# Rescheduling the first output gate's log-sigmoid in the attention pairs and the value eviction in the HGRN2 heads, on ScalarE and VectorE

A Trainium2 kernel in raw Bass, reviewed for correctness before it was run.

## The reference

~~~python
import jax, jax.numpy as jnp
from jax import lax
import numpy as np
D_MODEL = 1024
BATCH = 1
SEQ = 512
DEPTH = 1
CHUNK = 64
EPS = 1e-6
GMLP_BLOCK = 128
GMLP_GROUPS = 4
GMLP_GROUP_DIM = 128
GMLP_WIDTH = GMLP_GROUPS * GMLP_GROUP_DIM
HG_HEADS = 8
HG_DK = 128
HG_DV = D_MODEL // HG_HEADS
HG_WIDTH = HG_HEADS * HG_DK
HG_VWIDTH = HG_HEADS * HG_DV
N_BRANCH = 2
D_FF = 4 * D_MODEL
IN_SPLITS = (GMLP_WIDTH, GMLP_WIDTH, HG_WIDTH, HG_WIDTH, HG_VWIDTH, HG_VWIDTH, D_MODEL, D_MODEL)
IN_COLS = sum(IN_SPLITS)
def rmsnorm(x, g):
    xf = x.astype(jnp.float32)
    y = xf * lax.rsqrt(jnp.mean(xf * xf, axis=-1, keepdims=True) + EPS)
    return (y * g.astype(jnp.float32)).astype(x.dtype)
def layernorm(x, g, b):
    xf = x.astype(jnp.float32)
    mu = jnp.mean(xf, axis=-1, keepdims=True)
    xc = xf - mu
    y = xc * lax.rsqrt(jnp.mean(xc * xc, axis=-1, keepdims=True) + EPS)
    return (y * g.astype(jnp.float32) + b.astype(jnp.float32)).astype(x.dtype)
def chunk_causal_mask(n):
    c = jnp.arange(n) // CHUNK
    return c[None, :] <= c[:, None]
def gmlp_branch(zu, zv, ln_g, ln_b, w_s, b_s):
    B, S, _ = zu.shape
    nb = S // GMLP_BLOCK
    u = jax.nn.gelu(zu, approximate=False)
    v = layernorm(jax.nn.gelu(zv, approximate=False), ln_g, ln_b)
    v = v.reshape(B, nb, GMLP_BLOCK, GMLP_GROUPS, GMLP_GROUP_DIM)
    w = jnp.where(chunk_causal_mask(GMLP_BLOCK)[None], w_s, 0).astype(v.dtype)
    mixed = jnp.einsum('gqp,bnpgc->bnqgc', w, v) + b_s.T.astype(v.dtype)[None, None, :, :, None]
    return u * mixed.reshape(B, S, GMLP_WIDTH)
def hgrn2_lower_bounds(lb_param):
    p = jax.nn.softmax(lb_param.astype(jnp.float32), axis=0)
    return jnp.cumsum(p, axis=0) - p[0]
def hgrn2_chunkwise(q, k, v, log_f):
    B, S, H, DK = q.shape
    DV = v.shape[-1]
    nc = S // CHUNK
    def to_chunks(t):
        return t.reshape(B, nc, CHUNK, H, t.shape[-1]).transpose(1, 0, 3, 2, 4)
    tri = jnp.tril(jnp.ones((CHUNK, CHUNK), dtype=bool))[:, :, None]
    def step(state, inp):
        qb, kb, vb, gb = inp
        cum = jnp.cumsum(gb, axis=2)
        o_inter = jnp.einsum('bhtk,bhkv->bhtv', qb * jnp.exp(cum), state)
        rel = cum[:, :, :, None, :] - cum[:, :, None, :, :]
        decay = jnp.exp(jnp.where(tri, rel, -jnp.inf))
        scores = jnp.einsum('bhtk,bhsk,bhtsk->bhts', qb, kb, decay)
        o_intra = jnp.einsum('bhts,bhsv->bhtv', scores, vb)
        last = cum[:, :, -1:, :]
        k_dec = kb * jnp.exp(last - cum)
        state = state * jnp.exp(last[:, :, 0, :])[..., None] + jnp.einsum('bhsk,bhsv->bhkv', k_dec, vb)
        return state, o_inter + o_intra
    state0 = jnp.zeros((B, H, DK, DV), jnp.float32)
    _, out = lax.scan(step, state0, (to_chunks(q), to_chunks(k), to_chunks(v), to_chunks(log_f)))
    return out.transpose(1, 0, 3, 2, 4).reshape(B, S, H, DV)
def hgrn2_branch(zq, zf, zi, zo, lb, layer_idx, norm_g):
    B, S, _ = zq.shape
    dt = zq.dtype
    zf32 = zf.astype(jnp.float32)
    if layer_idx == 0:
        log_f = jax.nn.log_sigmoid(zf32)
        k = jax.nn.sigmoid(-zf32)
    else:
        f = lb[None, None, :] + (1.0 - lb[None, None, :]) * jax.nn.sigmoid(zf32)
        log_f = jnp.log(f)
        k = 1.0 - f
    q = jax.nn.silu(zq.astype(jnp.float32))
    heads = lambda t, d: t.reshape(B, S, HG_HEADS, d)
    o = hgrn2_chunkwise(heads(q, HG_DK), heads(k, HG_DK),
                        heads(zi.astype(jnp.float32), HG_DV), heads(log_f, HG_DK))
    o = rmsnorm(o, norm_g) * jax.nn.silu(heads(zo.astype(jnp.float32), HG_DV))
    return o.reshape(B, S, HG_VWIDTH).astype(dt)
def first_inputs(seed: int = 0) -> dict:
    key = jax.random.key(seed)
    ks = jax.random.split(key, 16)
    n = jax.random.normal
    f32 = jnp.float32
    return {
        "x": n(ks[0], (BATCH, SEQ, D_MODEL), f32),
        "w_in": n(ks[1], (DEPTH, D_MODEL, IN_COLS), f32) * D_MODEL ** -0.5,
        "gmlp_ln_g": 1.0 + 0.05 * n(ks[2], (DEPTH, GMLP_WIDTH), f32),
        "gmlp_ln_b": 0.02 * n(ks[3], (DEPTH, GMLP_WIDTH), f32),
        "gmlp_ws": n(ks[4], (DEPTH, GMLP_GROUPS, GMLP_BLOCK, GMLP_BLOCK), f32) * GMLP_BLOCK ** -0.5,
        "gmlp_bs": 1.0 + 0.05 * n(ks[5], (DEPTH, GMLP_GROUPS, GMLP_BLOCK), f32),
        "w_up_a": n(ks[6], (DEPTH, GMLP_WIDTH, D_MODEL), f32) * GMLP_WIDTH ** -0.5,
        "hg_lb": 0.5 * n(ks[7], (DEPTH, HG_WIDTH), f32),
        "hg_norm_g": 1.0 + 0.05 * n(ks[8], (DEPTH, HG_DV), f32),
        "w_up_b": n(ks[9], (DEPTH, HG_VWIDTH, D_MODEL), f32) * HG_VWIDTH ** -0.5,
        "w_out": n(ks[10], (DEPTH, D_MODEL, D_MODEL), f32) * D_MODEL ** -0.5,
        "norm_mix": 1.0 + 0.05 * n(ks[11], (DEPTH, D_MODEL), f32),
        "norm_ffn": 1.0 + 0.05 * n(ks[12], (DEPTH, D_MODEL), f32),
        "w_ff1": n(ks[13], (DEPTH, D_MODEL, D_FF), f32) * D_MODEL ** -0.5,
        "w_ff2": n(ks[14], (DEPTH, D_FF, D_MODEL), f32) * (0.5 * D_FF ** -0.5),
        "final_norm": 1.0 + 0.05 * n(ks[15], (D_MODEL,), f32),
    }
def first_block(x, w_in, gmlp_ln_g, gmlp_ln_b, gmlp_ws, gmlp_bs, w_up_a, hg_lb, hg_norm_g,
              w_up_b, w_out, norm_mix, norm_ffn, w_ff1, w_ff2, final_norm):
    split_points = [int(s) for s in np.cumsum(IN_SPLITS)[:-1]]
    lower_bounds = hgrn2_lower_bounds(hg_lb)
    for l in range(DEPTH):
        h = rmsnorm(x, norm_mix[l])
        proj = h @ w_in[l]
        zu, zv, zq, zf, zi, zo, g_a, g_b = jnp.split(proj, split_points, axis=-1)
        y_a = gmlp_branch(zu, zv, gmlp_ln_g[l], gmlp_ln_b[l], gmlp_ws[l], gmlp_bs[l]) @ w_up_a[l]
        y_b = hgrn2_branch(zq, zf, zi, zo, lower_bounds[l], l, hg_norm_g[l]) @ w_up_b[l]
        mix = jax.nn.sigmoid(g_a) * y_a + jax.nn.sigmoid(g_b) * y_b
        x = x + mix @ w_out[l]
        h = rmsnorm(x, norm_ffn[l])
        x = x + jnp.square(jax.nn.relu(h @ w_ff1[l])) @ w_ff2[l]
    return rmsnorm(x, final_norm)
DEPTH_2 = 2
N_A = DEPTH_2 // 2
N_B = DEPTH_2 - N_A
N_HEADS = 16
HEAD_DIM = D_MODEL // N_HEADS
CONV_W = 3
D_FF_2 = 2816
Q_BLOCK = 128
def rmsnorm_2(x, g):
    xf = x.astype(jnp.float32)
    y = xf * lax.rsqrt(jnp.mean(xf * xf, axis=-1, keepdims=True) + EPS)
    return (y * g).astype(x.dtype)
def causal_dwconv(u, w):
    width = w.shape[0]
    s = u.shape[1]
    up = jnp.pad(u, ((0, 0), (width - 1, 0), (0, 0)))
    return sum(up[:, i:i + s] * w[i] for i in range(width))
def short_conv_mixer(xn, w_in, conv_w, w_out):
    proj = xn @ w_in
    b, c, h = jnp.split(proj, 3, axis=-1)
    u = causal_dwconv(c * h, conv_w)
    return (b * u) @ w_out
def conv_ffn(xn, w_up, conv_w, w_down):
    up = xn @ w_up
    a, g = jnp.split(up, 2, axis=-1)
    a = causal_dwconv(a, conv_w)
    return (jax.nn.silu(a) * g) @ w_down
def forgetting_attention(q, k, v, c):
    bsz, nh, s_len, hd = q.shape
    nb = s_len // Q_BLOCK
    scale = hd ** -0.5
    qb = q.reshape(bsz, nh, nb, Q_BLOCK, hd).transpose(2, 0, 1, 3, 4)
    cb = c.reshape(bsz, nh, nb, Q_BLOCK).transpose(2, 0, 1, 3)
    kpos = jnp.arange(s_len)
    def one_block(args):
        q_i, c_i, i = args
        s = jnp.einsum('bhqd,bhkd->bhqk', q_i, k, preferred_element_type=jnp.float32) * scale
        s = s + c_i[..., None] - c[:, :, None, :]
        qpos = i * Q_BLOCK + jnp.arange(Q_BLOCK)
        s = jnp.where(kpos[None, :] <= qpos[:, None], s, -jnp.inf)
        p = jax.nn.softmax(s, axis=-1)
        return jnp.einsum('bhqk,bhkd->bhqd', p.astype(v.dtype), v)
    o = lax.map(one_block, (qb, cb, jnp.arange(nb)))
    return o.transpose(1, 0, 3, 2, 4).reshape(bsz, s_len, nh * hd)
def second_inputs(seed: int = 0) -> dict:
    key = jax.random.key(seed)
    ks = jax.random.split(key, 17)
    f32 = jnp.float32
    out_scale = (2 * DEPTH_2) ** -0.5
    def nrm(k, shape, scale):
        return jax.random.normal(k, shape, f32) * scale
    def gain(k, shape):
        return 1.0 + 0.02 * jax.random.normal(k, shape, f32)
    x = nrm(ks[0], (BATCH, SEQ, D_MODEL), 1.0)
    attn_norm = gain(ks[1], (DEPTH_2, D_MODEL))
    ffn_norm = gain(ks[2], (DEPTH_2, D_MODEL))
    a_w_in = nrm(ks[3], (N_A, D_MODEL, 3 * D_MODEL), D_MODEL ** -0.5)
    a_conv = nrm(ks[4], (N_A, CONV_W, D_MODEL), CONV_W ** -0.5)
    a_w_out = nrm(ks[5], (N_A, D_MODEL, D_MODEL), out_scale * D_MODEL ** -0.5)
    kv_norm = gain(ks[6], (D_MODEL,))
    w_kvf = jnp.concatenate([
        nrm(ks[7], (D_MODEL, 2 * D_MODEL), D_MODEL ** -0.5),
        nrm(ks[8], (D_MODEL, N_HEADS), 0.1 * D_MODEL ** -0.5),
    ], axis=1)
    b_f = jax.random.uniform(ks[9], (N_HEADS,), f32, 1.0, 6.0)
    k_norm = gain(ks[10], (HEAD_DIM,))
    b_w_qg = nrm(ks[11], (N_B, D_MODEL, 2 * D_MODEL), D_MODEL ** -0.5)
    q_norm = gain(ks[12], (N_B, HEAD_DIM))
    b_w_out = nrm(ks[13], (N_B, D_MODEL, D_MODEL), out_scale * D_MODEL ** -0.5)
    ffn_w_up = nrm(ks[14], (DEPTH_2, D_MODEL, 2 * D_FF_2), D_MODEL ** -0.5)
    ffn_conv = nrm(ks[15], (DEPTH_2, CONV_W, D_FF_2), CONV_W ** -0.5)
    ffn_w_down = nrm(ks[16], (DEPTH_2, D_FF_2, D_MODEL), out_scale * D_FF_2 ** -0.5)
    return {"x": x, "attn_norm": attn_norm, "ffn_norm": ffn_norm,
            "a_w_in": a_w_in, "a_conv": a_conv, "a_w_out": a_w_out,
            "kv_norm": kv_norm, "w_kvf": w_kvf, "b_f": b_f, "k_norm": k_norm,
            "b_w_qg": b_w_qg, "q_norm": q_norm, "b_w_out": b_w_out,
            "ffn_w_up": ffn_w_up, "ffn_conv": ffn_conv, "ffn_w_down": ffn_w_down}
def second_block(x, attn_norm, ffn_norm, a_w_in, a_conv, a_w_out, kv_norm, w_kvf, b_f,
              k_norm, b_w_qg, q_norm, b_w_out, ffn_w_up, ffn_conv, ffn_w_down):
    bsz, s_len, d = x.shape
    k = v = c = None
    for l in range(DEPTH_2):
        if l < N_A:
            xn = rmsnorm_2(x, attn_norm[l])
            x = x + short_conv_mixer(xn, a_w_in[l], a_conv[l], a_w_out[l])
        else:
            if l == N_A:
                h = rmsnorm_2(x, kv_norm)
                kvf = h @ w_kvf
                k_s = kvf[..., :d].reshape(bsz, s_len, N_HEADS, HEAD_DIM)
                v_s = kvf[..., d:2 * d].reshape(bsz, s_len, N_HEADS, HEAD_DIM)
                f_logit = (kvf[..., 2 * d:] + b_f).astype(jnp.float32)
                k = rmsnorm_2(k_s, k_norm).transpose(0, 2, 1, 3)
                v = v_s.transpose(0, 2, 1, 3)
                c = jnp.cumsum(jax.nn.log_sigmoid(f_logit), axis=1).transpose(0, 2, 1)
            j = l - N_A
            xn = rmsnorm_2(x, attn_norm[l])
            qg = xn @ b_w_qg[j]
            q = rmsnorm_2(qg[..., :d].reshape(bsz, s_len, N_HEADS, HEAD_DIM), q_norm[j])
            q = q.transpose(0, 2, 1, 3)
            o = forgetting_attention(q, k, v, c)
            o = o * jax.nn.sigmoid(qg[..., d:])
            x = x + o @ b_w_out[j]
        xn = rmsnorm_2(x, ffn_norm[l])
        x = x + conv_ffn(xn, ffn_w_up[l], ffn_conv[l], ffn_w_down[l])
    return x
def setup_inputs(seed=0):
    out = dict(first_inputs(seed))
    for name, value in second_inputs(seed + 1).items():
        if name != "x":
            out[name + "_2"] = value
    return out
def reference(
    x, w_in, gmlp_ln_g, gmlp_ln_b, gmlp_ws, gmlp_bs, w_up_a, hg_lb, hg_norm_g, w_up_b, w_out,
    norm_mix, norm_ffn, w_ff1, w_ff2, final_norm, attn_norm_2, ffn_norm_2, a_w_in_2, a_conv_2,
    a_w_out_2, kv_norm_2, w_kvf_2, b_f_2, k_norm_2, b_w_qg_2, q_norm_2, b_w_out_2, ffn_w_up_2,
    ffn_conv_2, ffn_w_down_2,
):
    x = first_block(
        x, w_in, gmlp_ln_g, gmlp_ln_b, gmlp_ws, gmlp_bs, w_up_a, hg_lb, hg_norm_g, w_up_b,
        w_out, norm_mix, norm_ffn, w_ff1, w_ff2, final_norm,
    )
    return second_block(
        x, attn_norm_2, ffn_norm_2, a_w_in_2, a_conv_2, a_w_out_2, kv_norm_2, w_kvf_2, b_f_2,
        k_norm_2, b_w_qg_2, q_norm_2, b_w_out_2, ffn_w_up_2, ffn_conv_2, ffn_w_down_2,
    )
_drawn_inputs = setup_inputs
def setup_inputs(seed=0):
    import zlib
    import numpy as np
    out = dict(_drawn_inputs(seed))
    spreads = {}
    factors = {'gmlp_ln_g': 3.265,
     'gmlp_ln_b': 8.0,
     'gmlp_bs': 2.757,
     'hg_norm_g': 2.942,
     'attn_norm_2': 3.383,
     'ffn_norm_2': 5.384,
     'kv_norm_2': 28.985,
     'k_norm_2': 31.997,
     'q_norm_2': 27.439}
    for name, (base, spread) in spreads.items():
        noise = np.random.default_rng([zlib.crc32(name.encode()), seed]).standard_normal(out[name].shape)
        drawn = base * np.exp(spread * noise) if base else spread * noise
        out[name] = __import__('jax').numpy.asarray(drawn.astype(out[name].dtype))
    for name, factor in factors.items():
        out[name] = (out[name] * factor).astype(out[name].dtype)
    return out
~~~

## The kernel before

This version passed the check below.

Parts that the change does not touch are left out, as marked.

~~~python
from contextlib import ExitStack, contextmanager
import numpy as np
import concourse.bass as bass
from concourse import mybir
P = 128
SEQ = 512
D = 1024
DT = D // P
GROUPS = 4
HEADS_H = 8
D_FF1 = 4 * D
FF1_CHUNKS = D_FF1 // D
D_FF2 = 2816
FF2_TILES = D_FF2 // P
FF2_CHUNKS = (8, 8, 6)
HEADS_A = 16
HEAD_DIM = 64
EPS = 1e-6
BLK = SEQ // P
HALVES = (64, 32, 16, 8, 4, 2, 1)
LEVELS = len(HALVES)
NEG = -1e30
EXP_AND_LOG = 6
ARENA = 17328
RING = 3
FEED = 2
FILL = [[("ga" if _i < DT else "gb", _i % DT) for _i in (2 * _h, 2 * _h + 1)] for _h in range(HEADS_H)]
ORDER = [("zv", i) for i in range(GROUPS)] + [("zu", i) for i in range(GROUPS)]
# ... lines 29 to 31 left out
for _name, _n in [("upb", 8), ("out1", 8), ("ff1", 64), ("conv_b", 8), ("conv_ch", 16), ("out2", 8),
                  ("ffn_0", 68), ("k", 8), ("f", 1), ("v", 4), ("qg", 1), ("v", 8), ("qg", 16), ("out3", 8), ("ffn_1", 68)]:
    ORDER += [(_name, i) for i in range(_n) if (_name, i) not in ORDER]
AT = {key: i for i, key in enumerate(ORDER)}
START = {name: i for (name, n), i in AT.items() if n == 0}
N_PANELS = len(ORDER)
LEVEL_GROUPS = ((0, 1), (2, 3), (4, 5), (6,))
GROUPS_L = len(LEVEL_GROUPS)
CONST_COLS, LATE_COLS, PARAM_COLS = {}, {}, {}
# ... lines 41 to 45 left out
N_CONST = _at
LATE = _at = CONST_COLS["reset"][0]
# ... lines 48 to 50 left out
N_LATE = _at - LATE
# ... lines 52 to 58 left out
N_PARAM = _at
# ... lines 60 to 63 left out
class Steps:
    def __init__(self, eng, sem):
        self.eng, self.sem, self.n = eng, sem, 0
    def done(self, ins):
        ins.then_inc(self.sem, 1)
        self.n += 1
        return ins
    def wait(self):
        self.eng.wait_ge(self.sem, self.n)
def build(nc, xT, panels, const, late, param, rows, ws, outT):
    F, R, BF = mybir.dt.float32, mybir.dt.float32r, mybir.dt.bfloat16
    ALU, AX = mybir.AluOpType, mybir.AxisListType
    ACT = mybir.ActivationFunctionType
    ctx = ExitStack()
    with ctx:
        def sb(name, shape, dt=F):
            return ctx.enter_context(nc.sbuf_tensor(name, shape, dt))
        def sem(name):
            return ctx.enter_context(nc.semaphore(name))
# ... lines 83 to 90 left out
        A, B = (a_hi, a_lo), (b_hi, b_lo)
# ... lines 92 to 152 left out
        OFF_P = [0, 128, 384, 768]
        OFF_T = [0, 5 * P, 8 * P, 4 * P]
# ... lines 155 to 158 left out
        logit, logit_a, log_c = (prob_t[:, 0, 0:SEQ], prob_t[:, 0, SEQ:2 * SEQ], prob_t[:, 1, 0:SEQ])
        gate, gate_l = squares, sum_sq
        forget = gm_hi[:, 0, :]
        halves_r, ones_r, sq_hi, sq_lo = gm_hi[:, 1, 0:P], gm_hi[:, 1, P:2 * P], gm_hi[:, 2, :], gm_hi[:, 3, :]
        ps = ctx.enter_context(nc.psum_tensor("ps", [P, 8, SEQ], F))
# ... lines 164 to 184 left out
        f_log, f_k, k_done, q_log, q_arg, q_sig, q_done, o_log, o_arg, o_sig, o_gate = (sem(n) for n in (
            "f_log", "f_k", "k_done", "q_log", "q_arg", "q_sig", "q_done", "o_log", "o_arg", "o_sig", "o_gate"))
        turned_v, turned_k, diag_made, copied_v, copied_k = (sem(n) for n in (
            "turned_v", "turned_k", "diag_made", "copied_v", "copied_k"))
        level_made, level_taken, kv_made, states_done = (sem(n) for n in (
            "level_made", "level_taken", "kv_made", "states_done"))
# ... lines 191 to 201 left out
        halves_made, sq_high, sq_low = sem("halves_made"), sem("sq_high"), sem("sq_low")
        q_squared, q_normed, gate_log, gate_arg, gate_done = (sem(n) for n in (
            "q_squared", "q_normed", "gate_log", "gate_arg", "gate_done"))
        S = START
        V_BANKS = ((2, 3, 4, 5), (6, 7, 2, 3))
# ... lines 207 to 217 left out
        SCORES = {(0, 3): (2, 0), (0, 2): (3, 0), (0, 0): (3, 384), (0, 1): (4, 0),
                  (1, 3): (5, 0), (1, 2): (6, 0), (1, 0): (6, 384), (1, 1): (7, 0)}
        SCORE_ORDER = [(side, b) for b in (3, 2, 0, 1) for side in (0, 1)]
        SOFTMAX_ORDER = [(side, b) for side in (0, 1) for b in (3, 2, 0, 1)]
        SCORES_BEFORE = (1, 5, 5, 7, 7, 7, 7, 8)
        MAXIMA_BEFORE = (1, 3, 3, 4, 5, 7, 7, 8)
        TURNED = [(2, [(0, 0, 0)]), (3, [(0, 3, 0), (0, 1, P)]), (5, [(1, 0, 0)]), (6, [(1, 3, 0), (1, 1, P)]),
# ... lines 225 to 274 left out
        def _(act):
            steps = Steps(act, act_steps)
            def high(p):
                if p >= N_PANELS:
# ... lines 279 to 282 left out
                nc.scalar.copy(w_hi[:, p % RING, :], w_raw[:, p % RING, :]).then_inc(w_high, 1)
            def split(dst, src, scale=None):
                return nc.scalar.activation(dst, src, ACT.Copy, scale=1.0 if scale is None else scale)
            def load_exp_and_log():
                act.add_instruction(mybir.InstLoadActFuncSet(
                    name=nc.get_next_instruction_name(), act_func_set_id=EXP_AND_LOG, ins=[], outs=[]))
            def root(r, src, inv_n, dst):
                act.wait_ge(sums_ready, r + 1)
                nc.scalar.activation(dst, src, ACT.Ln, bias=c("eps"), scale=inv_n).then_inc(sums_read, 1)
                act.wait_ge(sums_read, r + 1)
                nc.scalar.activation(dst, dst, ACT.Exp, scale=-0.5).then_inc(root_ready, 1)
            def stream_root(r):
                load_exp_and_log()
                root(r, ps[:, 7, :], 1.0 / D, inv_rms[:, :])
            def log_sigmoid_part(dst, src, done):
                steps.done(nc.scalar.activation(dst, src, ACT.Abs))
                steps.wait()
                steps.done(nc.scalar.activation(dst, dst, ACT.Exp, scale=-1.0))
                steps.wait()
                nc.scalar.activation(dst, dst, ACT.Ln, bias=1.0).then_inc(done, 1)
            def square_x(s, m):
                if s > 0 or m >= 2:
# ... lines 305 to 335 left out
            def norm_gmlp():
                act.wait_ge(ln_var, BLK)
                steps.done(nc.scalar.activation(ln_root[:, :], ln_mv[:, :, 1], ACT.Ln, bias=c("eps")))
                steps.wait()
                nc.scalar.activation(ln_inv[:, :], ln_root[:, :], ACT.Exp, scale=-0.5).then_inc(ln_rooted, 1)
            def split_gmlp(groups):
                for gr in groups:
# ... lines 343 to 351 left out
            def head(h, a):
# ... lines 353 to 359 left out
                if a is not None:
                    act.wait_ge(diag_made, a + 1)
                nc.scalar.activation(even(k), even(za), ACT.Exp)
                nc.scalar.activation(odd(k), odd_back(za), ACT.Exp).then_inc(k_done, 1)
                if a is not None:
                    act.wait_ge(o_arg, a + 1)
                    nc.scalar.activation(z_o[:, :], z_o[:, :], ACT.Exp).then_inc(o_sig, 1)
                high(p + 3)
                if h == HEADS_H - 1:
# ... lines 369 to 377 left out
                act.wait_ge(q_arg, h + 1)
                nc.scalar.activation(za[:, :], za[:, :], ACT.Exp).then_inc(q_sig, 1)
                act.wait_ge(spans_done, h * 3 + 1)
                nc.scalar.activation(qk[:, 0, :], qk[:, 0, :], ACT.Exp).then_inc(decays_done, 1)
                high(p + 5)
                if h in (3, 4):
                    split_gmlp((0, 1) if h == 3 else (2, 3))
                act.wait_ge(spans_done, h * 3 + 2)
                nc.scalar.activation(qk[:, 2:6, :], qk[:, 2:6, :], ACT.Exp).then_inc(decays_done, 1)
                if a is not None:
                    square_output(a)
                else:
                    high(p + 6)
                act.wait_ge(spans_done, h * 3 + 3)
                nc.scalar.activation(qk[:, 6:, :], qk[:, 6:, :], ACT.Exp).then_inc(decays_done, 1)
                nc.scalar.activation(qk[:, 1, :], cum[:, :], ACT.Exp)
                nc.scalar.activation(chunk_decay[:, :], cum[:, P - 1:SEQ:P], ACT.Exp).then_inc(decays_done, 1)
                if a is not None:
                    high(p + 6)
# ... lines 397 to 402 left out
            def copy_turned(a):
                act.wait_ge(turned_v, a + 1)
                nc.scalar.copy(v_nat[:, :, :], ps[:, 2, :].rearrange("p (b n) -> p b n", b=BLK)).then_inc(copied_v, 1)
                act.wait_ge(turned_k, a + 1)
# ... lines 407 to 413 left out
            def last_head(a):
# ... lines 415 to 417 left out
                act.wait_ge(o_arg, a + 1)
                nc.scalar.activation(z_o[:, :], z_o[:, :], ACT.Exp).then_inc(o_sig, 1)
                for n in range(3, 8):
                    high(p + n)
# ... lines 422 to 454 left out
            def ff1_up(ch):
                p0 = S["ff1"] + 16 * ch
                for m in range(DT):
                    high(p0 + m + FEED)
                    if ch == 0 and m == 0:
                        stream_root(R_FFN)
                    act.wait_ge(hid_raw, 8 * ch + (m + 1))
# ... lines 462 to 467 left out
            for m in range(DT):
# ... lines 469 to 474 left out
                nc.scalar.activation(squares[:, 1, :], x[:, m, :], ACT.Square,
                                     scale=gain("final_norm", m)).then_inc(final_sq, 1)
                act.wait_ge(final_sq, 2 * m + 2)
                split(x[:, m, :], x[:, m, :], gain("final_norm", m)).then_inc(x_final, 1)
# ... lines 479 to 495 left out
            def ffn(l):
# ... lines 497 to 499 left out
                for n, size in enumerate(FF2_CHUNKS):
                    for m in range(size):
                        p = p0 + 2 * m
                        high(p + FEED)
                        if n == 0 and m == 0:
                            stream_root(R_FFN1 if l else R_FFN0)
                        act.wait_ge(conv_done, m + (l * FF2_TILES + t0 + 1))
# ... lines 507 to 512 left out
                    t0 += size
                    if n == len(FF2_CHUNKS) - 1 and l == 0:
                        residual(p0, S_ATTN1, "kv", B)
                        split_total(S_ATTN1)
# ... lines 517 to 539 left out
            high(S["f"] + FEED)
            root_k(DT - 1)
            high(AT["v", 0] + FEED)
            act.wait_ge(l_abs, 1)
            steps.done(nc.scalar.activation(logit_a, logit_a, ACT.Exp, scale=-1.0))
            steps.wait()
            nc.scalar.activation(logit_a, logit_a, ACT.Ln, bias=1.0).then_inc(l_log, 1)
            high(AT["v", 1] + FEED)
            act.wait_ge(log_done, 1)
            split(forget, log_c).then_inc(forget_high, 1)
            high(AT["v", 2] + FEED)
            high(AT["v", 3] + FEED)
            high(AT["qg", 0] + FEED)
            act.wait_ge(evicted, AT["qg", 0] + 1)
            nc.scalar.activation(q_sq[:, :], q_raw[:, :], ACT.Square).then_inc(q_squared, 1)
            act.wait_ge(q_squared, 1)
            split(sq_hi, q_sq[:, :]).then_inc(sq_high, 1)
            for m in range(4, DT):
                high(AT["v", m] + FEED)
                if m == 5:
                    root(R_Q, ps[:, 4, :], 1.0 / HEAD_DIM, q_inv[:, :])
            def softmax(a):
                for (side, b), before in zip(SOFTMAX_ORDER, MAXIMA_BEFORE):
                    bk, at = SCORES[side, b]
                    act.wait_ge(maxed, a * 2 * BLK + before)
                    nc.scalar.activation(prob[side][:, OFF_P[b]:OFF_P[b] + P * (b + 1)], ps[:, bk, at:at + P * (b + 1)],
                                         ACT.Exp, bias=row_neg[:, side * BLK + b:side * BLK + b + 1],
                                         accum_out=row_sum[:, side * BLK + b:side * BLK + b + 1]).then_inc(exped, 1)
            def copy_prob(a):
                for side in range(2):
                    act.wait_ge(turned_p, a * len(TURNED) + 2 * side + 1)
                    nc.scalar.copy(prob_t[:, side, 0:SEQ], ps[:, 5 if side else 2, :]).then_inc(copied_even, 1)
                act.wait_ge(turned_p, a * len(TURNED) + 5)
                nc.scalar.copy(prob_t[:, :, OFF_T[2]:], ps[:, 7, :].rearrange("p (s n) -> p s n", s=2)).then_inc(copied_even, 1)
            def gate_exp(m):
                act.wait_ge(gate_arg, m + 1)
                nc.scalar.activation(gate[:, m % 2, :], gate_l[:, :], ACT.Exp).then_inc(gate_done, 1)
            def pair(m, a):
                p = AT["qg", 2 * m] if m is not None else None
                if a is not None:
                    softmax(a)
                if a == 0:
                    gate_exp(0)
                if a is not None and m is not None:
                    high(p + FEED)
                    act.wait_ge(evicted, p + 1)
                    nc.scalar.activation(q_sq[:, :], q_raw[:, :], ACT.Square).then_inc(q_squared, 1)
                    act.wait_ge(q_squared, m + 1)
                    split(sq_hi, q_sq[:, :]).then_inc(sq_high, 1)
                    high(p + FEED + 1)
                    root(R_Q + m, ps[:, 4, :], 1.0 / HEAD_DIM, q_inv[:, :])
                if a is not None:
                    copy_prob(a)
                if a is None:
                    high(AT["qg", 1] + FEED)
                if m is not None:
                    act.wait_ge(evicted, AT["qg", 2 * m + 1] + 1)
                    log_sigmoid_part(gate_l[:, :], gate[:, m % 2, :], gate_log)
                    if a is not None:
                        gate_exp(m)
                if a is not None:
                    act.wait_ge(attn_read, a + 1)
                    split(b_hi[:, a, :], o_all[:, :]).then_inc(hid_high, 1)
            for m in range(DT):
                pair(m, m - 1 if m > 0 else None)
            high(S["out3"] + FEED)
            pair(None, DT - 1)
            for m in range(DT):
                if m == 0:
                    high(S["out3"] + FEED + 1)
                elif m > 1:
                    high(S["out3"] + m + FEED)
                act.wait_ge(evicted, S["out3"] + m + 1)
                square_x(S_FFN1, m)
                split_x(m, "ffn_1", A)
            split_total(S_FFN1)
            ffn(1)
        @block.vector
        def _(dve):
            v = nc.vector
            steps = Steps(dve, dve_steps)
            def link(ins):
                steps.done(ins)
                steps.wait()
            def bank(p):
                return ps[:, bank_of(p), :]
            def wait_made(p):
                dve.wait_ge(made, p + 1)
            def scale_out(dst, p):
                wait_made(p)
                return v.tensor_tensor(dst, bank(p), inv_rms[:, :], ALU.mult)
            def wait_root(r):
                dve.wait_ge(root_ready, r + 1)
            def sum_squares(s, m):
                dve.wait_ge(squared, 8 * s + m + 1)
                src = ps[:, 4 + m % 2, :] if s == S_MIX else squares[:, m % 2, :]
                if m == 0:
                    v.tensor_copy(sum_sq[:, :], src).then_inc(summed, 1)
                else:
                    dve.wait_ge(summed, 8 * s + m)
                    v.tensor_tensor(sum_sq[:, :], sum_sq[:, :], src, ALU.add).then_inc(summed, 1)
# ... lines 641 to 675 left out
            def gmlp_bias():
                dve.wait_ge(ws_summed, 1)
                for gr in range(GROUPS):
                    at = slice(gr * P, (gr + 1) * P)
                    steps.done(v.scalar_tensor_tensor(mix_bias[:, at], ps[:, 7, at], gain("ln_b", gr), rows_sb[:, at],
                                                      ALU.mult, ALU.add))
                steps.wait()
            def gmlp_stats():
                for b in range(BLK):
# ... lines 685 to 687 left out
            def gmlp_out(gr):
                dve.wait_ge(mixed, gr + 1)
                bias = mix_bias[:, gr * P:(gr + 1) * P].unsqueeze(1).broadcast_to([P, BLK, P])
                v.scalar_tensor_tensor(zv[:, gr, :].rearrange("p (b n) -> p b n", b=BLK),
                                       ps[:, 2 + gr, :].rearrange("p (b n) -> p b n", b=BLK),
                                       gain("ln_g", gr), bias, ALU.mult, ALU.add).then_inc(mixed_read, 1)
            def gmlp_gate(gr):
                dve.wait_ge(mixed_read, gr + 1)
# ... lines 696 to 701 left out
            def take_levels(gr, a):
                if gr == 0 and a > 0:
                    dve.wait_ge(o_made, a)
                dve.wait_ge(level_made, a * GROUPS_L + (gr + 1))
# ... lines 706 to 737 left out
            def key_order(buf, first, across, half, column=1):
                steps = [[across, 2], [2 * half, SEQ // (4 * half)], [column, half]]
                return bass.AP(buf.tensor, buf.offset + first, [buf.ap[0]] + steps)
            def turn_back():
                for i, part in enumerate((even, odd_back)):
# ... lines 743 to 777 left out
                dve.wait_ge(o_sig, a + 1)
                v.tensor_tensor(silu_o[:, a % 2, :], silu_o[:, a % 2, :], z_o[:, :], ALU.mult).then_inc(o_gate, 1)
            def norm_output(a):
                wait_root(R_HEAD + a)
                link(v.scalar_tensor_tensor(o_tmp[:, :], ps[:, 7, :], gain("hg_norm"), o_inv[:, :],
                                            ALU.mult, ALU.mult))
                dve.wait_ge(o_gate, a + 1)
                v.tensor_tensor(o_tmp[:, :], o_tmp[:, :], silu_o[:, a % 2, :], ALU.mult).then_inc(y_b, 1)
                low_hid(a + (HID_HEADS + 1), a, o_tmp[:, :], B)
            def take_v(p):
                wait_made(p)
                v.tensor_tensor(even(vT), even(bank(p)), even(inv_rms), ALU.mult)
                v.tensor_tensor(odd(vT), odd_back(bank(p)), odd_back(inv_rms), ALU.mult).then_inc(evicted, 1)
            def head(h, a):
                p = AT["heads", 4 * h]
                if a is not None:
                    dve.wait_ge(q_done, h)
                scale_out(z[:, :], p).then_inc(evicted, 1)
                if a is not None:
                    take_levels(0, a)
                    dve.wait_ge(cum_done, h)
                dve.wait_ge(f_log, h + 1)
                link(v.scalar_tensor_tensor(g[:, :], z[:, :], 0.0, za[:, :], ALU.min, ALU.subtract))
                v.tensor_tensor(za[:, :], g[:, :], z[:, :], ALU.subtract).then_inc(f_k, 1)
                if a is not None:
                    squash_output(a)
                v.tensor_tensor_scan(cum[:, :], c("reset"), g[:, :], 0.0, ALU.mult, ALU.add).then_inc(cum_done, 1)
                dve.wait_ge(cum_done, h + 1)
                turn_back()
                if a is not None:
                    take_levels(1, a)
                    gate_output(a)
                dve.wait_ge(k_done, h + 1)
                scale_out(z[:, :], p + 1).then_inc(evicted, 1)
                if a is not None:
                    states(a)
                    take_levels(2, a)
                dve.wait_ge(q_log, h + 1)
                v.scalar_tensor_tensor(za[:, :], z[:, :], 0.0, za[:, :], ALU.min, ALU.subtract).then_inc(q_arg, 1)
                if a is not None:
                    take_levels(3, a)
                if a is None:
                    take_v(p + 2)
                dve.wait_ge(q_sig, h + 1)
                if a is not None:
                    dve.wait_ge(diag_made, a + 1)
                v.tensor_tensor(q[:, :], z[:, :], za[:, :], ALU.mult).then_inc(q_done, 1)
                dve.wait_ge(cum_keyed, h + 1)
                if a is not None:
                    dve.wait_ge(turned_k, a + 1)
                span(0).then_inc(spans_done, 1)
                span(1)
                span(2)
                if a is not None:
                    dve.wait_ge(turned_v, a + 1)
                    take_v(p + 2)
                span(3)
                span(4).then_inc(spans_done, 1)
                if a is None:
                    scale_out(silu_o[:, h % 2, :], p + 3).then_inc(evicted, 1)
                for n in range(5, LEVELS):
                    span(n)
                span(LEVELS).then_inc(spans_done, 1)
                if a is not None:
                    scale_out(silu_o[:, h % 2, :], p + 3).then_inc(evicted, 1)
                if a is None:
                    fill_out(p + 4)
                dve.wait_ge(q_done, h + 1)
                dve.wait_ge(decays_done, h * 4 + 2)
                decay_queries([1, 2, 3, 4])
                dve.wait_ge(decays_done, h * 4 + 3)
                decay_queries([5, 6, 7])
                if h in (1, 2):
                    for gr in (0, 1) if h == 1 else (2, 3):
                        gmlp_gate(gr)
                if h in (3, 4):
                    for gr in (0, 1) if h == 3 else (2, 3):
                        low_gmlp(gr)
                dve.wait_ge(decays_done, h * 4 + 4)
                v.tensor_tensor(qk[:, 1, :], qk[:, 1, :], q[:, :], ALU.mult).then_inc(queries_decayed, 1)
                if a is not None:
                    fill_out(p + 4)
                    norm_output(a)
                fill_out(p + 5)
            def last_head(a):
                p = S["upa"]
                take_levels(0, a)
                squash_output(a)
                fill_out(p)
                take_levels(1, a)
                fill_out(p + 1)
                gate_output(a)
                fill_out(p + 2)
                states(a)
                fill_out(p + 3)
                take_levels(2, a)
                take_levels(3, a)
# ... lines 875 to 905 left out
            def ff1_up(ch):
                p0 = S["ff1"] + 16 * ch
                for m in range(DT):
                    if ch == 0 and m == 0:
                        wait_root(R_FFN)
                    scale_out(relu[:, m % 2, :], p0 + m).then_inc(evicted, 1)
# ... lines 912 to 941 left out
            for m in range(DT):
                scale_out(conv_b[:, m, :], S["conv_b"] + m).then_inc(evicted, 1)
                steps.done(v.tensor_tensor(x[:, m, :], x[:, m, :], inv_final[:, :], ALU.mult))
            steps.wait()
            def convolve(dst, src, taps):
                link(v.tensor_scalar(dst, src[:, 2:SEQ + 2], taps[2], None, ALU.mult))
# ... lines 948 to 961 left out
            def ffn(l):
# ... lines 963 to 966 left out
                for n, size in enumerate(FF2_CHUNKS):
# ... lines 968 to 981 left out
                    last = n == len(FF2_CHUNKS) - 1
                    if last and l == 0:
                        residual(p0, S_ATTN1, X_KV, "kv", B)
                        rest_of_total(S_ATTN1)
# ... lines 986 to 1032 left out
            def take_values(half):
                wait_root(R_COL)
                wait_made(AT["v", 4 * half + 3])
                for b in range(BLK):
                    v.tensor_scalar(v_all[:, b, half * SEQ:(half + 1) * SEQ], ps[:, V_BANKS[half][b], :],
                                    inv_col[:, b:b + 1], None, ALU.mult).then_inc(evicted, 1)
            def norm_q(m):
                wait_root(R_Q + m)
                v.scalar_tensor_tensor(q_n[:, :], q_raw[:, :], q_gain[:, :], q_inv[:, :],
                                       ALU.mult, ALU.mult).then_inc(q_normed, 1)
            take_values(0)
            scale_out(q_raw[:, :], AT["qg", 0]).then_inc(evicted, 1)
            low_sq(DT, q_sq[:, :])
            norm_q(0)
            take_values(1)
            def maxima(a):
                for (side, b), before in zip(SOFTMAX_ORDER, SCORES_BEFORE):
                    bk, at = SCORES[side, b]
                    dve.wait_ge(scored, a * 2 * BLK + before)
                    v.tensor_reduce(row_neg[:, side * BLK + b:side * BLK + b + 1], ps[:, bk, at:at + P * (b + 1)],
                                    AX.X, ALU.max, negate=True).then_inc(maxed, 1)
            def scale_prob(a, side):
                dve.wait_ge(exped, a * 2 * BLK + (side + 1) * BLK)
                of = slice(side * BLK, (side + 1) * BLK)
                link(v.reciprocal(row_inv[:, of], row_sum[:, of]))
                for b in range(BLK):
                    at = prob[side][:, OFF_P[b]:OFF_P[b] + P * (b + 1)]
                    v.tensor_scalar(at, at, row_inv[:, side * BLK + b:side * BLK + b + 1], None,
                                    ALU.mult).then_inc(scaled, 1)
            def gate_out(m):
                dve.wait_ge(gate_log, m + 1)
                v.scalar_tensor_tensor(gate_l[:, :], gate[:, m % 2, :], 0.0, gate_l[:, :], ALU.min,
                                       ALU.subtract).then_inc(gate_arg, 1)
            def copy_prob(a):
                for side in range(2):
                    dve.wait_ge(turned_p, a * len(TURNED) + 2 * side + 2)
                    v.tensor_copy(prob_t[:, side, SEQ:2 * SEQ], ps[:, 6 if side else 3, :]).then_inc(copied_odd, 1)
            def pair(m, a):
                p = AT["qg", 2 * m] if m is not None else None
                if a is not None:
                    maxima(a)
                    if a == 0:
                        gate_out(0)
                    if a > 0:
                        low_hid(a + HID_ATTN, a - 1, o_all[:, :], B)
                    scale_prob(a, 0)
                if a is not None and m is not None:
                    scale_out(q_raw[:, :], p).then_inc(evicted, 1)
                if a is not None:
                    scale_prob(a, 1)
                if a is not None and m is not None:
                    low_sq(DT + m, q_sq[:, :])
                if a is not None:
                    copy_prob(a)
                if m is not None:
                    if a is not None:
                        norm_q(m)
                    scale_out(gate[:, m % 2, :], AT["qg", 2 * m + 1]).then_inc(evicted, 1)
                if a is not None:
                    dve.wait_ge(gate_done, a + 1)
                    dve.wait_ge(attended, a + 1)
                    v.tensor_tensor(o_all[:, :], ps[:, 4, :], gate[:, a % 2, :], ALU.mult).then_inc(attn_read, 1)
                if a is not None and m is not None:
                    gate_out(m)
                if m is None:
                    low_hid(a + (HID_ATTN + 1), a, o_all[:, :], B)
            for m in range(DT):
                pair(m, m - 1 if m > 0 else None)
            pair(None, DT - 1)
            residual(S["out3"], S_FFN1, X_FFN1, "ffn_1", A)
            rest_of_total(S_FFN1)
            ffn(1)
        @block.tensor
        def _(pe):
            def product(p, hi, lo, tiles=DT, ready=None, done=None, part=None, free=None):
                j = p % RING
                part = part or (0, tiles)
                if part[0] == 0:
                    pe.wait_ge(w_low, p + 1)
                    if p >= GROUPS:
                        pe.wait_ge(evicted, p - 1 if free is None else free)
                for kt in range(*part):
                    if ready is not None:
                        pe.wait_ge(ready, done + (kt + 1))
                    wh, wl = w_hi[:, j, kt * P:(kt + 1) * P], w_lo[:, j, kt * P:(kt + 1) * P]
                    o = ps[:, bank_of(p), :]
                    nc.tensor.matmul(o, wh, hi[:, kt, :], start=(kt == 0), stop=False)
                    nc.tensor.matmul(o, wh, lo[:, kt, :], start=False, stop=False)
                    ins = nc.tensor.matmul(o, wl, hi[:, kt, :], start=False, stop=(kt == tiles - 1))
                if part[1] == tiles:
                    ins.then_inc(made, 1)
            def sums(bank_n, weights, src):
                nc.tensor.matmul(ps[:, bank_n, :], weights, src, start=True, stop=True).then_inc(sums_ready, 1)
            def stream_sums(s):
                if s == S_MIX:
                    pe.wait_ge(c_in, 16)
                    pe.wait_ge(summed, 8)
                    sums(7, c("ones"), sum_sq[:, :])
                    return
# ... lines 1132 to 1134 left out
                nc.tensor.matmul(ps[:, 7, :], ones_r, sq_lo, start=False, stop=True).then_inc(sums_ready, 1)
            def linear(p0, n, hi, lo, ready, done, tiles=DT, stream=None):
                for m in range(n):
                    if m == 1 and stream is not None:
                        product(p0 + 1, hi, lo, tiles, part=(0, 3))
                        stream_sums(stream)
                        product(p0 + 1, hi, lo, tiles, part=(3, tiles))
                    else:
                        product(p0 + m, hi, lo, tiles, ready if m == 0 else None, done)
            def warm(cols):
                nc.tensor.matmul(ps[:, 7, 0:cols], scores[:, 0, :], scores[:, 0:cols // P, :], start=True, stop=True)
# ... lines 1146 to 1186 left out
            def turns(a):
# ... lines 1188 to 1192 left out
                for b in range(BLK):
                    ins = nc.tensor.transpose(ps[:, 2, b * P:(b + 1) * P], vT[:, b * P:(b + 1) * P], c("ident"))
                ins.then_inc(turned_v, 1)
                pe.wait_ge(decays_done, a * 4 + 1)
                if a > 0:
# ... lines 1198 to 1348 left out
            def values(m):
                p, half, kts = AT["v", m], m // 4, (m % 4 * 2, m % 4 * 2 + 1)
                pe.wait_ge(w_low, p + 1)
                for n, kt in enumerate(kts):
                    wh, wl = w_hi[:, p % RING, n * SEQ:(n + 1) * SEQ], w_lo[:, p % RING, n * SEQ:(n + 1) * SEQ]
                    for b in range(BLK):
                        if kt == 0 and half == 1 and b == 1:
                            pe.wait_ge(sums_read, R_K + DT)
                        if kt == 0 and half == 1 and b in (2, 3):
                            pe.wait_ge(evicted, AT["v", 0] + b - 1)
                        at, o = slice(b * P, (b + 1) * P), ps[:, V_BANKS[half][b], :]
# ... lines 1360 to 1378 left out
            for m in range(4):
                values(m)
            product(AT["qg", 0], a_hi, a_lo, DT, x_low, 8 * X_Q, free=S["f"] + 1)
            values(4)
            pe.wait_ge(evicted, AT["v", 0] + 4)
# ... lines 1384 to 1388 left out
            def score_heads(a):
                pe.wait_ge(q_normed, a + 1)
                for b in (3, 2, 0, 1):
                    if a > 0 and b == 1:
                        pe.wait_ge(attn_read, a)
                    for side in range(2):
# ... lines 1395 to 1429 left out
            def pair(m, a):
                p = AT["qg", 2 * m] if m is not None else None
                if a is not None:
                    score_heads(a)
# ... lines 1434 to 1442 left out
                else:
# ... lines 1444 to 1451 left out
                    product(out3 + 1, b_hi, b_lo, part=(7, DT))
            product(AT["qg", 1], a_hi, a_lo, free=S["f"] + 1)
            pe.wait_ge(forget_done, 1)
            pe.wait_ge(evicted, AT["v", 7] + 1)
# ... lines 1456 to 1460 left out
def constants():
# ... lines 1462 to 1469 left out
    reset = np.tile((np.arange(SEQ) % P != 0).astype(np.float32), (P, 1))
# ... lines 1471 to 1477 left out
    late = {"halves": (t[:, None] // HEAD_DIM == t[None, :] // HEAD_DIM),
            "mask_q": bf16(band == 0), "mask_k": bf16(np.where(band > 0, NEG, 0.0)),
            "onehot": -np.tile(np.eye(P // 4)[:, :HEADS_A], (4, 1))}
# ... lines 1481 to 1489 left out
def lay_out(i):
# ... lines 1491 to 1515 left out
    qp, gp = (by_panel(w) for w in np.split(i["b_w_qg_2"][0], 2, axis=1))
    qg = np.stack([qp, gp], axis=1).reshape(-1, P, D)
    stacks = {"zu": zu, "zv": zv, "ga": ga, "upa": by_panel(i["w_up_a"][0]), "heads": heads, "gb": gb,
              "upb": by_panel(i["w_up_b"][0]), "out1": by_panel(i["w_out"][0]), "ff1": np.concatenate(ff1),
              "conv_b": b, "conv_ch": conv_ch, "out2": by_panel(i["a_w_out_2"][0]), "ffn_0": ffn(0),
              "k": by_panel(kvf[:, :D]), "v": by_rows(kvf[:, D:2 * D]), "f": by_panel(forget), "qg": qg,
              "out3": by_panel(i["b_w_out_2"][0]), "ffn_1": ffn(1)}
    panels = np.stack([stacks[name][n] for name, n in ORDER])
    def cols(a):
        return a.reshape(-1, P).T
    parts = {"norm_mix": cols(i["norm_mix"][0]), "norm_ffn": cols(i["norm_ffn"][0]),
# ... lines 1527 to 1529 left out
             "hg_norm": i["hg_norm_g"][0][:, None], "k_norm": np.tile(i["k_norm_2"], 2)[:, None],
             "q_norm": np.tile(i["q_norm_2"][0], 2)[:, None], "b_f": b_f,
# ... lines 1532 to 1540 left out
def kernel(**inputs):
# ... lines 1542 to 1545 left out
    for name, a in lay_out({n: np.asarray(a) for n, a in inputs.items()}).items():
        a = np.ascontiguousarray(a)
        arrays[f"in_{name}"] = a
        args.append(nc.dram_tensor(f"in_{name}", a.shape, mybir.dt.from_np(a.dtype), kind="ExternalInput").ap())
    out = nc.dram_tensor("outT", (DT, P, SEQ), mybir.dt.float32, kind="ExternalOutput").ap()
# ... lines 1551 to 1554 left out
~~~

## The change

The change shortens stalls in two software pipelines. In the attention phase, the log-sigmoid of gate 0 leaves `pair(0, None)` and is spread through ScalarE's work in `pair(1, 0)`, so the first softmax is not queued behind it. VectorE's `gate_out(0)` and ScalarE's `gate_exp(0)` move later to match. In the HGRN2 heads, VectorE evicts the value panel with `take_v(p + 2)` before it waits for `q_sig`, which fills the gap while ScalarE computes the exponential and frees the PSUM bank earlier.

~~~diff
--- before.py
+++ after.py
@@ -577,27 +577,34 @@
             def pair(m, a):
                 p = AT["qg", 2 * m] if m is not None else None
                 if a is not None:
                     softmax(a)
-                if a == 0:
-                    gate_exp(0)
                 if a is not None and m is not None:
                     high(p + FEED)
+                    if a == 0:
+                        act.wait_ge(evicted, AT["qg", 1] + 1)
+                        steps.done(nc.scalar.activation(gate_l[:, :], gate[:, 0, :], ACT.Abs))
+                        steps.wait()
+                        steps.done(nc.scalar.activation(gate_l[:, :], gate_l[:, :], ACT.Exp, scale=-1.0))
                     act.wait_ge(evicted, p + 1)
                     nc.scalar.activation(q_sq[:, :], q_raw[:, :], ACT.Square).then_inc(q_squared, 1)
                     act.wait_ge(q_squared, m + 1)
                     split(sq_hi, q_sq[:, :]).then_inc(sq_high, 1)
                     high(p + FEED + 1)
+                    if a == 0:
+                        steps.wait()
+                        nc.scalar.activation(gate_l[:, :], gate_l[:, :], ACT.Ln, bias=1.0).then_inc(gate_log, 1)
                     root(R_Q + m, ps[:, 4, :], 1.0 / HEAD_DIM, q_inv[:, :])
                 if a is not None:
                     copy_prob(a)
                 if a is None:
                     high(AT["qg", 1] + FEED)
-                if m is not None:
+                if a == 0:
+                    gate_exp(0)
+                if m is not None and a is not None:
                     act.wait_ge(evicted, AT["qg", 2 * m + 1] + 1)
                     log_sigmoid_part(gate_l[:, :], gate[:, m % 2, :], gate_log)
-                    if a is not None:
-                        gate_exp(m)
+                    gate_exp(m)
                 if a is not None:
                     act.wait_ge(attn_read, a + 1)
                     split(b_hi[:, a, :], o_all[:, :]).then_inc(hid_high, 1)
             for m in range(DT):
@@ -815,10 +822,11 @@
                 dve.wait_ge(q_log, h + 1)
                 v.scalar_tensor_tensor(za[:, :], z[:, :], 0.0, za[:, :], ALU.min, ALU.subtract).then_inc(q_arg, 1)
                 if a is not None:
                     take_levels(3, a)
-                if a is None:
-                    take_v(p + 2)
+                if a is not None:
+                    dve.wait_ge(turned_v, a + 1)
+                take_v(p + 2)
                 dve.wait_ge(q_sig, h + 1)
                 if a is not None:
                     dve.wait_ge(diag_made, a + 1)
                 v.tensor_tensor(q[:, :], z[:, :], za[:, :], ALU.mult).then_inc(q_done, 1)
@@ -827,11 +835,8 @@
                     dve.wait_ge(turned_k, a + 1)
                 span(0).then_inc(spans_done, 1)
                 span(1)
                 span(2)
-                if a is not None:
-                    dve.wait_ge(turned_v, a + 1)
-                    take_v(p + 2)
                 span(3)
                 span(4).then_inc(spans_done, 1)
                 if a is None:
                     scale_out(silu_o[:, h % 2, :], p + 3).then_inc(evicted, 1)
@@ -1070,10 +1075,8 @@
             def pair(m, a):
                 p = AT["qg", 2 * m] if m is not None else None
                 if a is not None:
                     maxima(a)
-                    if a == 0:
-                        gate_out(0)
                     if a > 0:
                         low_hid(a + HID_ATTN, a - 1, o_all[:, :], B)
                     scale_prob(a, 0)
                 if a is not None and m is not None:
@@ -1086,8 +1089,10 @@
                     copy_prob(a)
                 if m is not None:
                     if a is not None:
                         norm_q(m)
+                    if a == 0:
+                        gate_out(0)
                     scale_out(gate[:, m % 2, :], AT["qg", 2 * m + 1]).then_inc(evicted, 1)
                 if a is not None:
                     dve.wait_ge(gate_done, a + 1)
                     dve.wait_ge(attended, a + 1)
~~~

## The check

The check is the build for the chip, then a run in the instruction-level simulator with its race detector on. The run must end, and the outputs must be finite and agree with the reference within bounds. The ways it can end:

A. it passes
B. a data race: two accesses to the same memory (SBUF, PSUM or DRAM) that nothing orders, a PSUM bank conflict among them
C. a semaphore race: a wait that different increments can meet, or an increment or clear that is not ordered with a wait and can change what the wait sees
D. deadlock or hang: instructions wait on each other for ever, whether the build finds the cycle, the simulator stops, or the run times out
E. NaN or inf turns up in an output or on the way
F. wrong values: finite, but they differ from the reference by more than the check allows
G. a read of memory that was never written or still holds another tile's data, or an access out of bounds
H. the build refuses the kernel: no space, an operand or instruction that the hardware rules do not allow, or a check of the builder such as low-precision accumulation
I. the chip stops the program with an error

## The review, before the run

**Value eviction in `head`.**
- `vT` is written by `take_v` and read by PE's transposes for head `a`. The wait `dve.wait_ge(turned_v, a + 1)` moved together with the write, so the order holds.
- PE posts `turned_v` before it waits on `decays_done, a * 4 + 1` and turns k. The wait therefore does not need k turned, and it needs nothing that VectorE does later in head `h`.
- `take_v` also needs `made` for panel p+2. `product(p + 2)` asks for `evicted >= p + 1`, and panel p is evicted at the start of the head.
- Between the new and old positions lie `q_done`, `cum_keyed` and `spans_done` 3h+1. Nothing shown makes panel p+2 depend on these.
- Head 0 already evicted v before `q_sig`, so neither the product nor a consumer of `evicted` can rely on the old order there. PE code for later heads is partly hidden, which leaves a small deadlock risk.
- `evicted` still rises in the order p, p+1, p+2, p+3.

**Gate semaphore counts.**
- `gate_log`: one for gate 0 inside `pair(1, 0)`, then m = 1..7, giving 8.
- `gate_arg`: `gate_out(0)`, then m = 1..7, giving 8.
- `gate_done`: `gate_exp(0)`, then m = 1..7, giving 8, against waits of `a + 1`.
- Each of the three has a single producer engine. The late `steps.wait()` still names the Exp's count, because the visible code between increments `q_squared`, `sq_high` and `w_high`.

**Deadlock around gate 0.**
- VectorE's `gate_out(0)` follows `norm_q(1)`, which needs `root_ready`. ScalarE issues the Ln that posts `gate_log` before that root, so the wait is already met.
- ScalarE's `gate_exp(0)` follows `copy_prob(0)`, whose inputs come from `scale_prob`.
- `scale_out(gate[:, 1, :], ...)` precedes VectorE's wait on `gate_done`, so ScalarE's next `evicted` wait is met. No cycle found.

**Cross-engine order on `gate` and `gate_l`.**
- Abs of gate 0 waits for `evicted` at panel qg 1.
- `gate_out(0)` waits for `gate_log`, and `gate_exp(0)` waits for `gate_arg`.
- The `o_all` product waits for `gate_done`. All of these are safe.

**ScalarE against itself on `gate_l`: least trust.** The new sequence in `pair(1, 0)` is:
- `gate_exp(0)`: `activation(gate[:, m % 2, :], gate_l[:, :], ACT.Exp)` reads `gate_l` and posts `gate_done` 1.
- `act.wait_ge(evicted, AT["qg", 2 * m + 1] + 1)` with m = 1.
- `log_sigmoid_part(gate_l[:, :], gate[:, 1, :], gate_log)`: its first Abs overwrites all of `gate_l`.

ScalarE never waits for `gate_done`. The `evicted` wait does not help, because VectorE increments it before its own `dve.wait_ge(gate_done, a + 1)`. The increment can land while the Exp is in flight, or before it starts. Only program order separates this read from the write.

Before the change, `gate_exp(0)` ran ahead of the Square and `act.wait_ge(q_squared, m + 1)`. That self-wait on a later ScalarE instruction retired the Exp before Abs. Later trips keep this protection: `gate_exp(m)` is followed in the next pair by a `q_squared` wait. Only m = 1 loses it.

The author treats same-engine write-after-read as needing a wait elsewhere. `act.wait_ge(final_sq, 2 * m + 2)` stands between a Square that reads `x[:, m, :]` and a split that overwrites it. VectorE's `dve.wait_ge(k_done, h + 1)` puts the k Exps that read `za` before ScalarE's next write of it. The Trainium skill's page "VectorE: DVE Perf Modes" says consecutive same-engine operations are not a data fence for read-after-write. A detector that takes issue order as no proof of completion would report this pair. One that accepts in-order write-after-read would let it pass.

**Other points.**
- Numerics are unchanged: the same Abs, Exp, Ln and Exp in the same table set.
- Shapes, space and initialised reads are unchanged. `gate_l` is written by Abs before any read of it as gate data.
- No new PSUM sharing was found. Bank p+2 is read earlier, after its `made` wait.

Chances: A 31, B 57, C 2, D 6, E 1, F 1, G 1, H 1, I 0.

Forecast: B

## The result

The version failed with a data race.

~~~text
RaceCondition: Single-core race (core 0)
WRITE(arena) without proper synchronization with prior op READ(arena) which is Activation instruction #762, but this WRITE is only synchronized with Activation instructions through #758.
Prior Instruction I-3659 : ACT Activation wait:S[gate_arg]>=1 out=[dt.float32@arena_set:[[17328, 128], [1, 512]]] in=[dt.float32@arena_set+1024:[[17328, 128], [1, 512]], 0, 1, 0] func=ActivationFunctionType.Exp  update:S[gate_done]++1
Current Instruction I-3661 : ACT Activation wait:S[evicted]>=265 out=[dt.float32@arena_set+1024:[[17328, 128], [1, 512]]] in=[dt.float32@arena_set+512:[[17328, 128], [1, 512]], 0, 1, 0] func=ActivationFunctionType.Abs  update:S[act_steps]++1
~~~

## The repair

A later version passed the same check. Against the failing version:

~~~diff
--- before.py
+++ after.py
@@ -594,18 +594,19 @@
                         steps.wait()
                         nc.scalar.activation(gate_l[:, :], gate_l[:, :], ACT.Ln, bias=1.0).then_inc(gate_log, 1)
                     root(R_Q + m, ps[:, 4, :], 1.0 / HEAD_DIM, q_inv[:, :])
                 if a is not None:
                     copy_prob(a)
                 if a is None:
                     high(AT["qg", 1] + FEED)
                 if a == 0:
                     gate_exp(0)
+                    act.wait_ge(gate_done, 1)
                 if m is not None and a is not None:
                     act.wait_ge(evicted, AT["qg", 2 * m + 1] + 1)
                     log_sigmoid_part(gate_l[:, :], gate[:, m % 2, :], gate_log)
                     gate_exp(m)
                 if a is not None:
                     act.wait_ge(attn_read, a + 1)
                     split(b_hi[:, a, :], o_all[:, :]).then_inc(hid_high, 1)
             for m in range(DT):
                 pair(m, m - 1 if m > 0 else None)
~~~

## Why

**The fault.** In `pair(1, 0)` on ScalarE, the moved call and the code after it now run in this order:

- `gate_exp(0)` issues `nc.scalar.activation(gate[:, m % 2, :], gate_l[:, :], ACT.Exp).then_inc(gate_done, 1)`, which reads `gate_l`.
- `act.wait_ge(evicted, AT["qg", 2 * m + 1] + 1)` follows, with m = 1.
- `log_sigmoid_part(gate_l[:, :], gate[:, m % 2, :], gate_log)` starts with an Abs that overwrites `gate_l`.

**Reading the message.** The prior instruction waits for `gate_arg` >= 1, and only `gate_exp(0)` waits for that value. It writes arena offset 0 (gate slot 0) and reads offset 1024, which is `gate_l`. The current instruction is the Abs. It reads offset 512 (gate slot 1) and writes offset 1024. It is a write-after-read on one engine, and nothing has proved that the read is done.

**Where #758 comes from.** Count back from the Exp, #762. `copy_prob(0)` on ScalarE issues three copies just before it: #759, #760 and #761. The activation before those is the second one of `root(R_Q + m, ...)`, which increments `root_ready`: #758.

On VectorE, `norm_q(1)` waits for that `root_ready`. `scale_out(gate[:, m % 2, :], AT["qg", 2 * m + 1])` comes after it and raises `evicted`. So the `evicted` wait carries knowledge of ScalarE's work through #758 and no further. VectorE waits for `gate_done` only after that `scale_out`, so the increment says nothing about the Exp.

**What the old order provided.** `gate_exp(0)` used to stand right after `softmax(a)`. Behind it came the Square that posts `q_squared` and then `act.wait_ge(q_squared, m + 1)`. That wait on a later ScalarE instruction covered the Exp before the Abs was reached. The move put the Exp behind that wait and set no other in its place.

Later trips are still covered. `gate_exp(m)` is ScalarE's last use of `gate_l` in one pair, and the next pair's `q_squared` wait lies between it and the next Abs. At m = 1 both gates are handled in one trip, so this is the only place in the code shown where ScalarE overwrites `gate_l` with no wait that covers its own earlier read.

**The repair.** It is one line, `act.wait_ge(gate_done, 1)`, directly after `gate_exp(0)`. The Exp itself raises `gate_done` to 1 on completion, so the read is finished before the Abs can be issued. The wait cannot stall for ever. The Exp needs only `gate_arg` 1, which VectorE's `gate_out(0)` posts after a `gate_log` that ScalarE has already issued.

This is a cure and not only silence: the missing order now exists. No other line was changed.

**Not part of the fault.** The earlier `take_v(p + 2)`, the later `gate_out(0)` and the early Abs, Exp and Ln of gate 0 all remain in the version that passed.

**Not settled.** The run stopped at this race, so it does not show what values the failing version would have produced. No timing is shown, so the cost of the new wait is unknown.

## On a chip

Nothing shown settles whether a chip would give wrong values. The Trainium skill's page "ScalarE: Activation LUTs" says back-to-back ACTIVATEs overlap by about 93 ns, and the skill elsewhere calls the ScalarE queue strict FIFO, but no page measures one ScalarE write overtaking an earlier ScalarE read. Both instructions walk the same 512 columns in the same order, so harm would require the Abs to catch up with the Exp, and no evidence shows that it does.

## The review in hindsight

The review named the cause and the letter. The step that decided it was to look for a wait between the Exp's read and the Abs's write and to test the only candidate: "The `evicted` wait does not help, because VectorE increments it before its own `dve.wait_ge(gate_done, a + 1)`." The message confirms this, since the Abs was synchronized only through #758.

The comparison with the old order was also right: the `q_squared` self-wait had covered the Exp, and "Only m = 1 loses it." The one-line repair, placed at that spot only, agrees.

The 31 left on A came from doubt over whether the detector accepts issue order as proof of completion. The review had already found a strong hint in the code, `act.wait_ge(final_sq, 2 * m + 2)`, a wait between a read and an overwrite on the same engine.

## What to carry to other kernels

When an instruction is moved, list the waits it used to precede: a self-wait kept for another buffer may have been the only thing that retired its read. Under this race detector, program order alone did not order a ScalarE write after an earlier ScalarE read, so a scratch buffer that ScalarE uses again needs a wait or an explicit drain that covers the last reader. To judge whether a cross-engine wait covers it, follow all the waits the other engine passed before its increment, through third engines too, and find the latest instruction of the reading engine that they prove complete. When work from a peeled iteration is folded into a later trip, check that trip separately.
